# Attention inner loops of the two-stream layer: float32r row-max transpose, paired deferral of the value matmuls, and full 128-row blocks in neighborhood attention

A Trainium2 kernel in Tile, reviewed for correctness before it was run.

## The reference

~~~python
import jax, jax.numpy as jnp
from jax import lax
import numpy as np
D_MODEL = 1024
BATCH = 1
SEQ = 128
DEPTH = 2
DEC_BATCH = 1
DEC_SEQ = 1024
PAST_LEN = 128
GRID_W = 64
HEAD_DIM = 64
CONV_CH = D_MODEL // 4
CONV_K = 31
ATTN_W = (D_MODEL - CONV_CH) // 2
GQA_HEADS = ATTN_W // HEAD_DIM
GQA_KV_HEADS = GQA_HEADS // 3
GQA_GROUP = GQA_HEADS // GQA_KV_HEADS
NA_HEADS = ATTN_W // HEAD_DIM
D_FF = 4 * D_MODEL
NA_WIN_R = 8
NA_WIN_C = 16
NA_CB = 16
NA_KC = NA_CB + NA_WIN_C
Q_BLOCK = 128
ROPE_THETA = 10000.0
EPS = 1e-6
NEG_INF = -1e30
kernel_name = 'hybrid_conv_gqa_natten_prefix_dit'
def _rms(x, g):
    xf = x.astype(jnp.float32)
    y = xf * lax.rsqrt(jnp.mean(xf * xf, axis=-1, keepdims=True) + EPS)
    return (y * g.astype(jnp.float32)).astype(x.dtype)
def _layer_norm(x, g, b):
    xf = x.astype(jnp.float32)
    mu = jnp.mean(xf, axis=-1, keepdims=True)
    var = jnp.mean(jnp.square(xf - mu), axis=-1, keepdims=True)
    y = (xf - mu) * lax.rsqrt(var + EPS)
    return (y * g.astype(jnp.float32) + b.astype(jnp.float32)).astype(x.dtype)
def _modulation(cvec, w, b):
    m = (jax.nn.silu(cvec) @ w + b)[:, None, :]
    return jnp.split(m, 6, axis=-1)
def _axial_rope(x):
    n = x.shape[1]
    t = jnp.arange(n)
    positions = ((t // GRID_W).astype(jnp.float32), (t % GRID_W).astype(jnp.float32))
    half = HEAD_DIM // 2
    quarter = half // 2
    inv = 1.0 / (ROPE_THETA ** (jnp.arange(quarter, dtype=jnp.float32) * 2.0 / half))
    xf = x.astype(jnp.float32)
    parts = []
    for axis_i, p in enumerate(positions):
        seg = xf[..., axis_i * half:(axis_i + 1) * half]
        ang = p[:, None] * inv[None, :]
        cos = jnp.cos(ang)[None, :, None, :]
        sin = jnp.sin(ang)[None, :, None, :]
        s1, s2 = seg[..., :quarter], seg[..., quarter:]
        parts.append(s1 * cos - s2 * sin)
        parts.append(s2 * cos + s1 * sin)
    return jnp.concatenate(parts, axis=-1).astype(x.dtype)
def _blocked_attention(q, k, v):
    B, Lq, Hkv, G, Dh = q.shape
    nb = Lq // Q_BLOCK
    qb = jnp.moveaxis(q.reshape(B, nb, Q_BLOCK, Hkv, G, Dh), 1, 0)
    scale = Dh ** -0.5
    def one(qblk):
        s = jnp.einsum('bqhgd,bkhd->bhgqk', qblk, k, preferred_element_type=jnp.float32) * scale
        p = jax.nn.softmax(s, axis=-1).astype(v.dtype)
        return jnp.einsum('bhgqk,bkhd->bqhgd', p, v)
    out = lax.map(one, qb)
    return jnp.moveaxis(out, 0, 1).reshape(B, Lq, Hkv * G * Dh)
def _neighborhood_attention(q, k, v, kc, vc, rpb):
    B, S, H, Dh = q.shape
    rows = S // GRID_W
    wr = min(NA_WIN_R, rows)
    ncb = GRID_W // NA_CB
    qg = q.reshape(B, rows, ncb, NA_CB, H, Dh)
    kg = k.reshape(B, rows, GRID_W, H, Dh)
    vg = v.reshape(B, rows, GRID_W, H, Dh)
    m = np.arange(ncb)
    qcols = m[:, None] * NA_CB + np.arange(NA_CB)[None, :]
    kb = np.clip(m * NA_CB - NA_WIN_C // 2, 0, GRID_W - NA_KC)
    kcols = kb[:, None] + np.arange(NA_KC)[None, :]
    cs = np.clip(qcols - NA_WIN_C // 2, 0, GRID_W - NA_WIN_C)
    col_mask = (kcols[:, None, :] >= cs[..., None]) & (kcols[:, None, :] < cs[..., None] + NA_WIN_C)
    col_off = np.clip(kcols[:, None, :] - qcols[..., None] + NA_WIN_C - 1, 0, 2 * NA_WIN_C - 2)
    col_bias = rpb.astype(jnp.float32)[:, :, col_off]
    scale = Dh ** -0.5
    def one_row(r):
        rs = jnp.clip(r - wr // 2, 0, rows - wr)
        kr = lax.dynamic_slice_in_dim(kg, rs, wr, axis=1)[:, :, kcols]
        vr = lax.dynamic_slice_in_dim(vg, rs, wr, axis=1)[:, :, kcols]
        qr = lax.dynamic_index_in_dim(qg, r, axis=1, keepdims=False)
        row_off = rs + jnp.arange(wr) - r + NA_WIN_R - 1
        bias = jnp.take(col_bias, row_off, axis=1).transpose(0, 2, 3, 1, 4)
        s_loc = jnp.einsum('bmqhd,bamkhd->bhmqak', qr, kr, preferred_element_type=jnp.float32) * scale + bias[None]
        s_loc = jnp.where(col_mask[None, None, :, :, None, :], s_loc, NEG_INF)
        s_loc = s_loc.reshape(B, H, ncb, NA_CB, wr * NA_KC)
        s_ctx = jnp.einsum('bmqhd,bkhd->bhmqk', qr, kc, preferred_element_type=jnp.float32) * scale
        p = jax.nn.softmax(jnp.concatenate([s_loc, s_ctx], axis=-1), axis=-1).astype(v.dtype)
        p_loc = p[..., :wr * NA_KC].reshape(B, H, ncb, NA_CB, wr, NA_KC)
        p_ctx = p[..., wr * NA_KC:]
        return (jnp.einsum('bhmqak,bamkhd->bmqhd', p_loc, vr)
                + jnp.einsum('bhmqk,bkhd->bmqhd', p_ctx, vc))
    out = lax.map(one_row, jnp.arange(rows))
    return jnp.moveaxis(out, 0, 1).reshape(B, S, H * Dh)
def _conv_module(u, dw_w, dw_b, ln_g, ln_b):
    a, g = jnp.split(u, 2, axis=-1)
    h = a * jax.nn.sigmoid(g)
    h = lax.conv_general_dilated(h, dw_w[:, None, :], window_strides=(1,),
                                 padding=[(CONV_K // 2, CONV_K // 2)],
                                 dimension_numbers=('NWC', 'WIO', 'NWC'),
                                 feature_group_count=CONV_CH) + dw_b
    return jax.nn.silu(_layer_norm(h, ln_g, ln_b))
def _layer(x, mod, lw, ctx):
    (n1, n2, w_in, dw_w, dw_b, ln_g, ln_b, aqg, akg, nqg, nkg, rpb, w_out, w1, w2) = lw
    sh1, sc1, g1, sh2, sc2, g2 = mod
    B, L, _ = x.shape
    h = _rms(x, n1) * (1 + sc1) + sh1
    sizes = [2 * CONV_CH, GQA_HEADS * HEAD_DIM, GQA_KV_HEADS * HEAD_DIM, GQA_KV_HEADS * HEAD_DIM,
             NA_HEADS * HEAD_DIM, NA_HEADS * HEAD_DIM, NA_HEADS * HEAD_DIM]
    idx = [int(s) for s in np.cumsum(sizes)[:-1]]
    u_conv, qa, ka, va, qn, kn, vn = jnp.split(h @ w_in, idx, axis=-1)
    a_out = _conv_module(u_conv, dw_w, dw_b, ln_g, ln_b)
    qa = _rms(qa.reshape(B, L, GQA_HEADS, HEAD_DIM), aqg)
    ka = _rms(ka.reshape(B, L, GQA_KV_HEADS, HEAD_DIM), akg)
    va = va.reshape(B, L, GQA_KV_HEADS, HEAD_DIM)
    qn = _rms(qn.reshape(B, L, NA_HEADS, HEAD_DIM), nqg)
    kn = _rms(kn.reshape(B, L, NA_HEADS, HEAD_DIM), nkg)
    vn = vn.reshape(B, L, NA_HEADS, HEAD_DIM)
    if ctx is None:
        b_out = _blocked_attention(qa.reshape(B, L, GQA_KV_HEADS, GQA_GROUP, HEAD_DIM), ka, va)
        c_out = _blocked_attention(qn[:, :, :, None, :], kn, vn)
        new_ctx = (ka, va, kn, vn)
    else:
        ck_a, cv_a, ck_n, cv_n = ctx
        qa = _axial_rope(qa)
        ka = _axial_rope(ka)
        b_out = _blocked_attention(qa.reshape(B, L, GQA_KV_HEADS, GQA_GROUP, HEAD_DIM),
                                   jnp.concatenate([ka, ck_a], axis=1),
                                   jnp.concatenate([va, cv_a], axis=1))
        c_out = _neighborhood_attention(qn, kn, vn, ck_n, cv_n, rpb)
        new_ctx = None
    x = x + g1 * (jnp.concatenate([a_out, b_out, c_out], axis=-1) @ w_out)
    h = _rms(x, n2) * (1 + sc2) + sh2
    x = x + g2 * (jnp.square(jax.nn.relu(h @ w1)) @ w2)
    return x, new_ctx
def setup_inputs(seed: int = 0) -> dict:
    key = jax.random.key(seed)
    ks = jax.random.split(key, 32)
    f32 = jnp.float32
    nrm = lambda k, shape, s: jax.random.normal(k, shape, f32) * s
    D = D_MODEL
    in_w = 2 * CONV_CH + (GQA_HEADS + 2 * GQA_KV_HEADS) * HEAD_DIM + 3 * NA_HEADS * HEAD_DIM
    return {
        'x_prompt': nrm(ks[0], (BATCH, SEQ, D), 1.0),
        'x_sample': nrm(ks[1], (DEC_BATCH, DEC_SEQ, D), 1.0),
        'cache_attn_k': nrm(ks[2], (DEC_BATCH, DEPTH, PAST_LEN, GQA_KV_HEADS, HEAD_DIM), 1.0),
        'cache_attn_v': nrm(ks[3], (DEC_BATCH, DEPTH, PAST_LEN, GQA_KV_HEADS, HEAD_DIM), 1.0),
        'cache_na_k': nrm(ks[4], (DEC_BATCH, DEPTH, PAST_LEN, NA_HEADS, HEAD_DIM), 1.0),
        'cache_na_v': nrm(ks[5], (DEC_BATCH, DEPTH, PAST_LEN, NA_HEADS, HEAD_DIM), 1.0),
        'c': nrm(ks[6], (DEC_BATCH, D), 1.0),
        'c_ctx': nrm(ks[7], (D,), 1.0),
        'ada_w': nrm(ks[8], (DEPTH, D, 6 * D), 0.5 * D ** -0.5),
        'ada_b': nrm(ks[9], (DEPTH, 6 * D), 0.02),
        'norm1_g': 1.0 + nrm(ks[10], (DEPTH, D), 0.05),
        'norm2_g': 1.0 + nrm(ks[11], (DEPTH, D), 0.05),
        'w_in': nrm(ks[12], (DEPTH, D, in_w), D ** -0.5),
        'conv_dw_w': nrm(ks[13], (DEPTH, CONV_K, CONV_CH), CONV_K ** -0.5),
        'conv_dw_b': nrm(ks[14], (DEPTH, CONV_CH), 0.02),
        'conv_ln_g': 1.0 + nrm(ks[15], (DEPTH, CONV_CH), 0.05),
        'conv_ln_b': nrm(ks[16], (DEPTH, CONV_CH), 0.02),
        'attn_q_g': 1.0 + nrm(ks[17], (DEPTH, HEAD_DIM), 0.05),
        'attn_k_g': 1.0 + nrm(ks[18], (DEPTH, HEAD_DIM), 0.05),
        'na_q_g': 1.0 + nrm(ks[19], (DEPTH, HEAD_DIM), 0.05),
        'na_k_g': 1.0 + nrm(ks[20], (DEPTH, HEAD_DIM), 0.05),
        'na_rpb': nrm(ks[21], (DEPTH, NA_HEADS, 2 * NA_WIN_R - 1, 2 * NA_WIN_C - 1), 0.5),
        'w_out': nrm(ks[22], (DEPTH, D, D), D ** -0.5),
        'mlp_w1': nrm(ks[23], (DEPTH, D, D_FF), D ** -0.5),
        'mlp_w2': nrm(ks[24], (DEPTH, D_FF, D), D_FF ** -0.5),
    }
def reference(x_prompt, x_sample, cache_attn_k, cache_attn_v, cache_na_k, cache_na_v, c, c_ctx,
              ada_w, ada_b, norm1_g, norm2_g, w_in, conv_dw_w, conv_dw_b, conv_ln_g, conv_ln_b,
              attn_q_g, attn_k_g, na_q_g, na_k_g, na_rpb, w_out, mlp_w1, mlp_w2):
    xp = x_prompt
    xs = x_sample
    ak, av, nk, nv = [], [], [], []
    for l in range(DEPTH):
        lw = (norm1_g[l], norm2_g[l], w_in[l], conv_dw_w[l], conv_dw_b[l], conv_ln_g[l], conv_ln_b[l],
              attn_q_g[l], attn_k_g[l], na_q_g[l], na_k_g[l], na_rpb[l], w_out[l], mlp_w1[l], mlp_w2[l])
        mod_ctx = _modulation(c_ctx[None, :], ada_w[l], ada_b[l])
        xp, (k_a, v_a, k_n, v_n) = _layer(xp, mod_ctx, lw, None)
        ak.append(k_a)
        av.append(v_a)
        nk.append(k_n)
        nv.append(v_n)
        mod_lat = _modulation(c, ada_w[l], ada_b[l])
        ctx = (cache_attn_k[:, l], cache_attn_v[:, l], cache_na_k[:, l], cache_na_v[:, l])
        xs, _ = _layer(xs, mod_lat, lw, ctx)
    new_attn_k = jnp.stack(ak, axis=1)
    new_attn_v = jnp.stack(av, axis=1)
    new_na_k = jnp.stack(nk, axis=1)
    new_na_v = jnp.stack(nv, axis=1)
    return (xp, xs, new_attn_k, new_attn_v, new_na_k, new_na_v)
_drawn_inputs = setup_inputs
def setup_inputs(seed=0):
    import zlib
    import numpy as np
    out = dict(_drawn_inputs(seed))
    spreads = {}
    factors = {'cache_attn_k': 8.0,
     'cache_attn_v': 8.0,
     'cache_na_k': 4.127,
     'cache_na_v': 3.272,
     'conv_dw_b': 8.0,
     'conv_ln_g': 7.632,
     'conv_ln_b': 8.0,
     'attn_q_g': 8.0,
     'na_q_g': 8.0,
     'na_rpb': 45.872}
    for name, (base, spread) in spreads.items():
        noise = np.random.default_rng([zlib.crc32(name.encode()), seed]).standard_normal(out[name].shape)
        drawn = base * np.exp(spread * noise) if base else spread * noise
        out[name] = __import__('jax').numpy.asarray(drawn.astype(out[name].dtype))
    for name, factor in factors.items():
        out[name] = (out[name] * factor).astype(out[name].dtype)
    return out
~~~

## The kernel before

This version passed the check below.

Parts that the change does not touch are left out, as marked.

~~~python
from contextlib import ExitStack
from functools import partial
from itertools import chain
import numpy as np
import concourse.bass as bass
import concourse.tile as tile
from concourse import mybir
from concourse._compat import with_exitstack
from concourse.masks import make_identity
F32 = mybir.dt.float32
F32R = mybir.dt.float32r
ACTF = mybir.ActivationFunctionType
ALU = mybir.AluOpType
AX = mybir.AxisListType
D = 1024
NS = 1024
NP = 128
NT = NS + NP
KT = D // 128
DEPTH = 2
CONV_K = 31
DH = 64
EPS = 1e-6
NEG = -1e30
SEGS = [(0, 512), (512, 512), (1024, 128), (1024, 64), (1088, 64)]
HT, HH = 576, 288
ARENA = 229344 - 64 * NT
EARLY, LEAD = 8, 3
POOL_TAPS = 22
GPOOL = 6
SCAN = 12
CW = NS + 15 + NP
STEPS = {"A5": 1, "VN": 3}
NORM_WAYS = "vmpvmpvm"
def f32(ap):
    return ap.bitcast(F32)
@with_exitstack
def hybrid_step(ctx, tc, I, O, depth=DEPTH):
    nc = tc.nc
    pers = ctx.enter_context(tc.tile_pool(name="pers", bufs=1))
    dram = ctx.enter_context(tc.tile_pool(name="dram", bufs=1, space=bass.MemoryType.DRAM))
    psum = ctx.enter_context(tc.tile_pool(name="psum", bufs=1, space=bass.MemoryType.PSUM))
    N_S, N_T, N_U = 18, 18, 19
    count = [0]
    def nm(p):
        count[0] += 1
        return f"{p}{count[0]}"
    def S(shape, dt=F32, n="s"):
        return pers.tile([128] + list(shape), dt, tag="S", bufs=N_S, name=nm(n))
    def T(shape, dt=F32, n="t"):
        return pers.tile([128] + list(shape), dt, tag="T", bufs=N_T, name=nm(n))
    def U(shape, dt=F32, n="u"):
        return pers.tile([128] + list(shape), dt, tag="U", bufs=N_U, name=nm(n))
    def V(shape, n="v"):
        return pers.tile([128] + list(shape), F32, tag="V", bufs=24, name=nm(n))
    def h_views():
        out = {si: tuple([HA[c + k // 2][:, k % 2 * 512:k % 2 * 512 + 512] for k in range(KT)] for c in two)
               for si, two in enumerate(((4, 8), (0, 12)))}
        out[2] = tuple([HA[8 * x + k][:, 1024:NT] for k in range(KT)] for x in range(2))
        return out
    def c_block(x, kt, t):
        return HA[8 * t + 4 * x + kt // 2][:, kt % 2 * HT:kt % 2 * HT + HT]
    def c_put(si, kt, o, n):
        if si < 2:
            return [tuple(c_block(x, kt, si)[:, o:o + n] for x in range(2)) + (slice(0, n),)]
        return [tuple(c_block(x, kt, t)[:, 512:HT] for x in range(2)) + (slice(64 * t, 64 * t + 64),) for t in range(2)]
    def P(n="ps"):
        return psum.tile([128, 512], F32, tag="p", bufs=8, name=nm(n))
    mm = nc.tensor.matmul
    def act(out, in_, func, scale=1.0, bias=0.0, **k):
        nc.scalar.activation(out=out, in_=in_, func=func, scale=scale, bias=bias, **k)
    def acopy(out, in_):
        nc.scalar.copy(out, in_)
    def tt(out, a, b, op, eng=None):
        (eng or nc.vector).tensor_tensor(out=out, in0=a, in1=b, op=op)
    def stt(out, a, s, b, op0, op1):
        nc.vector.scalar_tensor_tensor(out=out, in0=a, scalar=s, in1=b, op0=op0, op1=op1)
    def ts(out, a, s1, op0, s2=None, op1=None):
        k = {} if op1 is None else {"op1": op1}
        nc.vector.tensor_scalar(out=out, in0=a, scalar1=s1, scalar2=s2, op0=op0, **k)
    ident = pers.tile([128, 128], F32, name="ident")
    ones = pers.tile([128, 128], F32, name="ones")
    eps = pers.tile([128, 1], F32, name="eps")
    colmask = pers.tile([128, 64], F32, name="colmask")
    HA, HF = ([nc.alloc_sbuf_tensor_at(f"{n}{i}", [128, NT], dt, offset=ARENA + 4 * NT * i)[:, :] for i in range(16)]
              for n, dt in (("HA", F32R), ("HF", F32)))
    silc = pers.tile([128, KT, 2], F32, name="silc")
    vecs, gains, mod, A1, A2 = {}, {}, {}, {}, {}
    for l in range(depth):
        vecs[l] = pers.tile([128, 132], F32, name=f"vecs{l}")
        mod[l] = pers.tile([128, 2, 48], F32, name=f"mod{l}")
        A1[l] = pers.tile([128, 2, KT], F32, name=f"A1_{l}")
        A2[l] = pers.tile([128, 2, KT], F32, name=f"A2_{l}")
    dx = [dram.tile([128, KT, NT], F32, name=f"dx{l}") for l in range(depth)]
    dy = [dram.tile([128, KT, NT], F32, name=f"dy{l}") for l in range(depth)]
    sd = [dram.tile([EARLY, 128, 2 * HT], F32, name=f"sd{l}") for l in range(depth)]
    hd = [dram.tile([7, 16, 128, HT], F32, name=f"hd{l}") for l in range(depth)]
    X = {}
# ... lines 99 to 108 left out
    def load(out, in_, eng=None):
        (eng or nc.sync).dma_start(out=out, in_=in_)
    stores = []
    def store(out, in_):
        stores.append([3, out, in_])
    def flush(every=False):
        for x in stores:
            x[0] -= 1
        while stores and (every or stores[0][0] <= 0):
            _, out, in_ = stores.pop(0)
            load(out, in_)
    def split(raw, hi, lo, eng=None):
        acopy(hi, raw)
        tt(lo, raw, f32(hi), ALU.subtract, eng)
    def rsq_start(q, y, m):
# ... lines 124 to 136 left out
    def modulation(l, groups, first=False):
        todo = [(r, k) for r in groups for k in range(KT)]
        ready = []
        def fetch():
            if todo:
                r, k = todo.pop(0)
                if first:
                    if k % 2 == 0:
# ... lines 145 to 152 left out
                for c in range(r * 2048, (r + 1) * 2048, 512):
                    aw = T([512], n="aw")
                    load(aw, I["ada_w"][l, k * 128:(k + 1) * 128, c:c + 512])
                    four.append(aw)
                ready.append(four)
        for _ in range(6 if first else 1):
            fetch()
        if first:
            ps = P("psmod")
            nc.vector.memset(ps, 0.0)
            yield
            fetch()
            fetch()
        yield
        for r in groups:
            if not first:
                ps = P("psmod")
                nc.vector.memset(ps, 0.0)
                yield
            for k in range(KT):
                aw = ready.pop(0)
                for j in range(4):
                    mm(ps[32 * j:32 * j + 2, :], silc[:, k, :], aw[j], start=(k == 0), stop=(k == KT - 1))
                if not first:
                    fetch()
                yield
            mt = T([512], n="mt")
            nc.vector.tensor_copy(mt, ps)
            yield
            pt = P("psmt")
            for b in range(4):
                nc.tensor.transpose(pt[:, b * 128:(b + 1) * 128], mt[:, b * 128:(b + 1) * 128], ident)
            ptv = pt.rearrange("p (b j x) -> p j b x", b=4, j=4, x=32)
            for s in range(2):
                tt(mod[l][:, s, r * 16:(r + 1) * 16].rearrange("p (j b) -> p j b", j=4), ptv[:, :, :, s],
# ... lines 188 to 199 left out
    class Norm:
        def __init__(self, si, engines=(nc.gpsimd, nc.vector)):
            self.si, self.n = si, SEGS[si][1]
            self.acc, self.engines = [], engines
        def add(self, k):
            x = xs(k, self.si)
            room = T if self.n > 128 else U
            if len(self.acc) < 2:
                a = room([self.n], n="nacc")
                act(like(self.si, a), x, ACTF.Square)
                self.acc.append(a)
            else:
                sq = room([self.n], n="nsq")
                act(like(self.si, sq), x, ACTF.Square)
                tt(self.acc[k % 2], self.acc[k % 2], sq, ALU.add, self.engines[k % 2])
        def rstd(self):
            tt(self.acc[0], self.acc[0], self.acc[1], ALU.add)
            yield
            ps = P("psn")
            mm(ps[:, 0:self.n], ones, self.acc[0], start=True, stop=True)
            room = T if self.n > 128 else U
            y = room([self.n], n="rstd")
# ... lines 222 to 224 left out
            self.rstd_all = y
            self.acc = None
    def norm_out(parts, hi, lo):
        late = None
        for k in range(KT):
            way, jobs, c = NORM_WAYS[k], [], 0
            for si, rb, A, B in parts:
                n = SEGS[si][1]
                t = (T if n > 128 else U)([n], n="nx")
                jobs.append((t, hi[k][:, c:c + n], lo[k][:, c:c + n], xs(k, si), rb, A[:, k:k + 1], B[:, k:k + 1], partial(like, si)))
                c += n
            for t, _, _, x, rb, a, _, see in jobs:
                if way == "p":
                    tt(see(t), x, see(rb), ALU.mult, nc.gpsimd)
                else:
                    stt(see(t), x, a, see(rb), ALU.mult, ALU.mult)
            if late is not None:
                late()
            for t, h, _, _, _, a, b, _ in jobs:
                act(h if way == "v" else t, t, ACTF.Identity, scale=a if way == "p" else 1.0, bias=b)
                if way != "v":
                    acopy(h, t)
            def late(way=way, jobs=jobs):
                for t, h, l, _, _, _, b, _ in jobs:
                    if way == "v":
                        stt(l, t, b, f32(h), ALU.add, ALU.subtract)
                    else:
                        tt(l, t, f32(h), ALU.subtract, nc.gpsimd)
            if k == KT - 1:
                late()
            if k % 2:
                yield
# ... lines 257 to 264 left out
    def x_in(si, xt, nrm):
        n = SEGS[si][1]
        for k in range(KT):
            ps = P("psx")
            for i in range(n // 128):
                nc.tensor.transpose(ps[:, i * 128:(i + 1) * 128], xt(i, k), ident)
            nc.vector.tensor_copy(xs(k, si), like(si, ps[:, 0:n]))
            nrm.add(k)
            if k % 2:
                yield
    def prologue(pr):
        nc.scalar.preload_act_table_set("natural_log_exp_and_others")
        make_identity(nc, ident)
        nc.vector.memset(ones, 1.0)
        nc.vector.memset(eps, EPS)
        cc = U([KT, 2], n="cc")
        xt = [S([1024], n="xt") for _ in range(4)]
        for i in range(4):
            load(xt[i], I["x_sample"][i * 128:(i + 1) * 128, :])
        load(cc, I["cc"])
        load(vecs[0], I["vecs"][0])
        xh = [HF[8 + i][:, 0:1024] for i in range(4)]
        for i in range(4):
            load(xh[i], I["x_sample"][(i + 4) * 128:(i + 5) * 128, :])
        xp = [T([512], n="xtp") for _ in range(2)]
        for b in range(2):
            load(xp[b], I["x_prompt"][:, b * 512:(b + 1) * 512])
        m0 = modulation(0, [0], True)
        next(m0)
        sg = U([KT, 2], n="sg")
# ... lines 295 to 314 left out
        for _ in range(2):
            next(m0)
        pr.prep(nc.gpsimd)
        for _ in range(2):
            pr.fetch()
# ... lines 320 to 324 left out
        run(m0)
        first = norm1(pr.L, 0, norms[0], True)
        next(first)
        pr.prep()
# ... lines 329 to 332 left out
        yield
        yield from together(norm1(pr.L, 2, norms[2], True), norm1(pr.L, 1, norms[1], True))
    COLS = {"V0": [(0, 128), (256, 128)], "V1": [(128, 128), (384, 128)], "VN": [(2048, 256)]}
    for i in range(6):
        COLS[f"A{i}"] = [(512 + 256 * i, 256)]
    ORDER = ["V0", "V1", "A0", "A1", "A2", "A3", "A4", "A5", "VN"]
    GROUPS = [(0, 2), (2, 2), (4, 2), (6, 2), (8, 1)]
    def heads4(a, nt):
        return a.rearrange("p t (h d) -> p t h d", d=64)
    def head_stats(x, nt):
        n = nt * (x.shape[2] // 64)
        sq = T([nt, x.shape[2]], n="sq")
        act(sq, x, ACTF.Square)
        ss = V([n], "ss")
        nc.vector.tensor_reduce(out=ss, in_=sq.rearrange("p t (h d) -> p (t h) d", d=64), op=ALU.add, axis=AX.X)
        y = V([n], "y")
        rsq_start(ss, y, DH)
        return x, nt, n, ss, y
    def head_norm(x, nt, n, ss, y):
        rsq_end(ss, y, V([n], "nt"), DH)
        w = x.shape[2]
        xn = T([nt, w], n="xn")
        tt(heads4(xn, nt), heads4(x, nt), y.rearrange("p (t h) -> p t h", t=nt).unsqueeze(3).to_broadcast([128, nt, w // 64, 64]), ALU.mult)
        return xn
    class Layer:
        pass
    def make_layer(l):
        L = Layer()
        L.l, L.unit, L.step, L.prepared, L.tabs = l, -1, -1, False, None
        L.dd = {c: dram.tile([128, 9, n * 128], F32, name=f"dd{c}_{l}")
                for c, n in (("A0", 4), ("A1", 4), ("A2", 2), ("A3", 4), ("A4", 4), ("A5", 2))}
        L.dv = {c: dram.tile([128, 9, n * 64], F32, name=f"dv{c}_{l}") for c, n in (("A2", 2), ("A5", 2), ("VN", 4))}
        return L
    def layer_tables(l):
        g4 = pers.tile([128, 4, 64], F32, tag="gains", bufs=1, name=nm("gains"))
        gains[l] = g4
        load(g4, I["gains"][l:l + 1].to_broadcast([128, 4, 64]))
        cost, sint = T([8, DH], n="cost"), T([8, DH], n="sint")
        load(cost, I["cost"])
# ... lines 372 to 376 left out
        for i in range(2):
            g = gains[l][:, i, :]
            ct, st = tabs[0][i], tabs[1][i]
            nc.gpsimd.tensor_tensor(out=ct, in0=cost, in1=g.unsqueeze(1).to_broadcast([128, 8, 64]), op=ALU.mult)
            for s in range(2):
                def half(a, h):
                    return a.rearrange("p t (x s i) -> p t x s i", x=2, s=2)[:, :, :, h, :]
                gs = g.rearrange("p (x s i) -> p x s i", x=2, s=2)[:, :, 1 - s, :].unsqueeze(1).to_broadcast([128, 8, 2, 16])
                nc.gpsimd.tensor_tensor(out=half(st, s), in0=half(sint, s), in1=gs, op=ALU.mult)
        yield tabs
    def swapped(a, h):
        return a.rearrange("p (h x s i) -> p h x s i", x=2, s=2, i=16)[:, :, :, h, :]
    def gain(o, xn, i, nt, L):
        nh = xn.shape[2] // 64
        g = gains[L.l][:, i, :].unsqueeze(1).unsqueeze(1).to_broadcast([128, nt, nh, 64])
        nc.gpsimd.tensor_tensor(out=heads4(o, nt), in0=heads4(xn, nt), in1=g, op=ALU.mult)
    def post_rope(L, c, t, nt, xn, o):
        parts = [(0, 4, 0)] if c == "A0" else [(0, 2, 0), (128, 2, 1)]
# ... lines 395 to 496 left out
    OFFS = [(0, 0, 512), (1, 512, 512), (2, NS + 15, 128)]
# ... lines 498 to 615 left out
    def conv_all(L):
# ... lines 617 to 619 left out
        for si, o, n in OFFS:
# ... lines 621 to 646 left out
            for j in range(2):
                a = L.acc[j][:, o:o + n]
                act(a, a, ACTF.Identity, scale=cvec(l, 1, j), bias=cvec(l, 2, j))
                yield
# ... lines 651 to 657 left out
    def conv_out(L):
        yield from L.conv
        for si, o, n in OFFS:
            for j in range(2):
                a = L.acc[j][:, o:o + n]
                for chi, clo, c in c_put(si, j, 0, n):
                    acopy(chi, a[:, c])
                    yield
                    tt(clo, a[:, c], f32(chi), ALU.subtract)
                    yield
        L.acc = None
    class Box:
        pass
    def trans4(srcs):
        ps = P("pstr")
        for j, a in enumerate(srcs):
            nc.tensor.transpose(ps[:, j * 128:(j + 1) * 128], a, ident)
        return ps
    def dup(L, kind, h):
# ... lines 677 to 679 left out
    def kv_load(L, kind, p, ck, cv):
        out = []
        v, vp, vc = S([8, 128], n="v"), U([128], n="vp"), U([128], n="vc")
        for j in range(2):
            h = 2 * p + j
# ... lines 685 to 687 left out
            for d in range(2):
                load(b.cd[:, d * 64:(d + 1) * 64], ck[:, h, :])
            c = slice(j * 64, (j + 1) * 64)
            b.v, b.vp, b.vc = v[:, :, c], vp[:, c], vc[:, c]
            out.append(b)
        src = L.dv["A2"] if kind == "ka" else L.dv["A5"] if p == 0 else L.dv["VN"][:, :, (p - 1) * 128:p * 128]
        load(v, src[:, 0:8, :])
        load(vp, src[:, 8, :])
        load(vc.rearrange("p (h d) -> p h d", h=2), cv[:, 2 * p:2 * p + 2, :])
        return out
    def k_build(b, with_max):
        b.k1 = S([NT], F32R, n="k1")
        b.kp = U([128], F32R, n="kp")
        if with_max:
            b.k2 = S([NT], F32R, n="k2")
            acopy(b.k2[64:65, :], ones[64:65, 0:1].to_broadcast([1, NT]))
        for srcs, dst in (
            ([b.kd[:, i] for i in range(4)], [(b.k1, 0, 512)]),
            ([b.kd[:, i] for i in range(4, 8)], [(b.k1, 512, 512)]),
            ([b.cd, b.kd[:, 8]], [(b.k1, 1024, 128), (b.kp, 0, 128)]),
        ):
            ps = trans4(srcs)
            c = 0
            for t, o, n in dst:
                acopy(t[:, o:o + n], ps[:, c:c + n])
                if with_max and t is b.k1:
                    acopy(b.k2[0:64, o:o + n], ps[0:64, c:c + n])
                c += n
            yield
# ... lines 717 to 729 left out
    def q_begin(t, n):
        ps = trans4([t[:, i] for i in range(n)])
        q1 = (T if n > 1 else U)([n * 128], F32R, n="q1")
        acopy(q1, ps[:, 0:n * 128])
        return ps, q1
    def q_end(ps, q1, n, whole):
# ... lines 736 to 739 left out
    def limit(bias, on):
        v = bias.rearrange("p (r k) -> p r k", k=64)
        if on:
            nc.gpsimd.memset(v[64:128, 2, :], NEG)
            nc.gpsimd.memset(v[0:64, 10, :], NEG)
        else:
            nc.gpsimd.tensor_copy(v[64:128, 2, :], v[64:128, 16, :])
    class Direct:
        def __init__(self, L, kt, si, o, kb):
            self.L, self.kt, self.si, self.o, self.kb = L, kt, si, o, kb
        def score(self, ps, q, k):
            mm(ps, q[0], k, start=True, stop=False)
            mm(ps, q[1], k, start=False, stop=True)
        def scores_prompt(self, qs):
            ps = P("pssp")
            self.p, self.nmx = [], []
            for j in range(2):
                self.score(ps[:, j * 128:(j + 1) * 128], qs[j], self.kb[j].kp)
            for j in range(2):
                mx = V([1], "mx")
                nc.vector.tensor_reduce(out=mx, in_=ps[:, j * 128:(j + 1) * 128], op=ALU.max, axis=AX.X, negate=True)
                self.p.append(U([128], n="pp"))
                self.nmx.append(mx)
            self.blocks = [(0, 128, [b.vp for b in self.kb])]
            self.src = [ps[:, j * 128:(j + 1) * 128] for j in range(2)]
        def scores_na(self, qs, t, bias):
            edge = t < 2 or t > 5
            r0 = 0 if t < 2 else (8 if t > 5 else 2 * t - 4)
            nr = 6 if edge else 7
            o = (t % 4) * 128
            na = nr * 64
            n = na + 256
            if t in (2, 6):
                for x in bias:
                    limit(x, t == 2)
            pb = P("psb")
            self.p, self.nmx = [], []
            jobs, todo = [], []
            def pair(base, step, m):
                return bass.AP(base.tensor, base.offset, [list(base.ap[0]), [step, 2], [1, m]])
            for j in range(2):
                q = [x[:, o:o + 128] for x in qs[j]]
                k1, bf = self.kb[j].k1, bias[j]
                p = S([n], n="p")
                pa = P("psa")
                b = pb[:, j * 256:(j + 1) * 256]
                d0 = r0 - 2 * t + 6
                k0 = (r0 + nr) * 64
                z = (d0 + nr) * 64
                main = [(pa[:, 0:na], q, k1[:, r0 * 64:k0])]
                rest = [(b, q, pair(k1[:, k0:k0 + 128], NS - k0, 128))]
                bb = pair(bf[:, z:z + 128], 14 * 64 - z, 128)
                parts = [(p[:, 0:na], pa[:, 0:na], bf[:, d0 * 64:d0 * 64 + na]),
                         (p[:, na:n].rearrange("p (a b) -> p a b", a=2), b.rearrange("p (a b) -> p a b", a=2), bb)]
                todo += main + rest if j == 0 else rest + main
                jobs.append(parts if j == 0 else parts[::-1])
                self.p.append(p)
            for x in todo:
                self.score(*x)
            for parts in jobs:
                mx, nmx = V([2], "mx"), V([1], "nmx")
                for i, (d, s, bi) in enumerate(parts):
                    nc.vector.tensor_tensor_reduce(out=d, in0=s, in1=bi, op0=ALU.add, op1=ALU.max, scale=1.0, scalar=-3.0e38,
                                                   accum_out=mx[:, i:i + 1])
                nc.vector.tensor_reduce(out=nmx, in_=mx, op=ALU.max, axis=AX.X, negate=True)
                self.nmx.append(nmx)
            def v(i, k=128):
                return [b.v[0:k, i, :] for b in self.kb]
            vc = [x.vc for x in self.kb]
            self.blocks = [(128 * i, 128, v(r0 // 2 + i)) for i in range(4)]
            self.blocks += [(512, 128, vc)] if edge else [(576, 128, vc), (512, 64, v(t + 2, 64))]
            self.src = self.p
        def exps(self):
            self.sm = V([2], "sm")
            for j in range(2):
                act(self.p[j], self.src[j], ACTF.Exp, bias=self.nmx[j], accum_out=self.sm[:, j:j + 1])
            self.src = None
        def transposes(self):
            r = V([2], "rs")
            nc.vector.reciprocal(out=r, in_=self.sm)
            self.r = U([128], n="r")
            nc.gpsimd.tensor_copy(self.r.rearrange("p (j d) -> p j d", j=2), r.unsqueeze(2).to_broadcast([128, 2, 64]))
            nb = len(self.blocks)
            self.at = {}
            groups = [[(j, i) for i in range(4)] for j in range(2)] if nb > 4 else []
            groups.append([(j, i) for i in range(4 if nb > 4 else 0, nb) for j in range(2)])
            for g, jobs in enumerate(groups):
                ps = P("pspt")
                pt = (T if nb > 1 else U)([len(jobs) * 128] if nb > 1 else [128], n="pt") if nb > 1 else None
                if pt is None:
                    pts = [U([128], n="pt") for _ in jobs]
                runs = []
                for x, (j, i) in enumerate(jobs):
                    o, n, _ = self.blocks[i]
                    c = slice(x * 128, (x + 1) * 128)
                    nc.tensor.transpose(ps[0:n, c], self.p[j][:, o:o + n], ident)
                    self.at[j, i] = pt[0:n, c] if pt is not None else pts[x]
                    if runs and runs[-1][1] == n and pt is not None:
                        runs[-1][2] = x + 1
                    else:
                        runs.append([x, n, x + 1])
                for a, n, b in runs:
                    c = slice(a * 128, b * 128)
                    (nc.vector.tensor_copy if g == 0 and nb > 1 else nc.scalar.copy)(pt[0:n, c] if pt is not None else pts[a], ps[0:n, c])
            self.p = None
        def pv(self):
            ps = P("pspv")
            nb = len(self.blocks)
            for i, (_, _, v) in enumerate(self.blocks):
                for j in range(2):
                    mm(ps[64 * j:64 * j + 64, 0:128], v[j], self.at[j, i], start=(i == 0), stop=(i == nb - 1))
            nc.tensor.transpose(ps[:, 128:256], self.r, ident)
            self.rb = U([128], n="rb")
            acopy(self.rb, ps[:, 128:256])
            self.ps = ps
            self.at = None
        def end(self):
            L, kt = self.L, self.kt
            cc = U([128], n="cc")
            tt(cc, self.ps[:, 0:128], self.rb, ALU.mult)
            for chi, clo, c in c_put(self.si, kt, self.o, 128):
                acopy(chi, cc[:, c])
                tt(clo, cc[:, c], f32(chi), ALU.subtract, nc.gpsimd)
    def gqa(L):
        l = L.l
        units = [(p, si) for p in range(3) for si in range(2)]
        qd, qp, qs = {}, {}, {}
        kb = kv_load(L, "ka", 0, I["cache_attn_k"][l], I["cache_attn_v"][l])
        def load_q(u):
            p, si = units[u]
# ... lines 870 to 872 left out
        def prep(u):
            p, si = units[u]
            ps, q1 = q_begin(qd[u][0], 4)
            yield
            ps2, q12 = q_begin(qd[u][1], 4)
            qs[u] = [q_end(ps, q1, 4, False)]
            yield
            qs[u].append(q_end(ps2, q12, 4, False))
            del qd[u], ps, ps2
            if u + 1 < len(units):
                load_q(u + 1)
            mx = [V([4, 3], "mx") for _ in range(2)]
            nmx = []
            def down(j):
                n = V([4], "nmx")
                nc.vector.tensor_reduce(out=n, in_=mx[j], op=ALU.max, axis=AX.X, negate=True)
                nmx.append(n)
            def spread(j):
                ps = P("psnm")
                for qt in range(4):
                    mm(ps[64:65, qt * 128:(qt + 1) * 128], nmx[j][:, qt:qt + 1], ident, start=True, stop=True)
                acopy(qs[u][j][1][64:65, :], ps[64:65, :])
            todo = [(j, qt, b) for j in range(2) for qt in range(4) for b in range(3)]
            n = 0
            while todo:
                for _ in range(24 * (n + 1) // SCAN - 24 * n // SCAN):
                    j, qt, b = todo.pop(0)
                    ps = P("psm")
                    mm(ps[:, 0:384], qs[u][j][0][:, qt * 128:(qt + 1) * 128], kb[(2 * p + j) // 3].k1[:, b * 384:(b + 1) * 384],
                       start=True, stop=True)
                    nc.vector.tensor_reduce(out=mx[j][:, qt, b:b + 1], in_=ps[:, 0:384], op=ALU.max, axis=AX.X)
                n += 1
                if n == SCAN // 2 + 1:
                    down(0)
# ... lines 907 to 912 left out
        def prompt(p):
# ... lines 914 to 916 left out
            yield
            q = [q_end(*st[j], 1, True) for j in range(2)]
            yield
            yield
            d = Direct(L, 2 + p, 2, 0, [kb[(2 * p + j) // 3] for j in range(2)])
            d.scores_prompt(q)
            yield
# ... lines 924 to 928 left out
            yield
            d.pv()
            yield
            d.end()
        def end(u, acc, R):
            p, si = units[u]
            yield
            yield
            ps = P("pssum")
            for j in range(2):
                mm(ps[64 * j:64 * j + 64, :], ones[:, 0:64], R[:, j, :], start=True, stop=True)
            r, t = T([512], n="rr"), T([512], n="rt")
            act(r, ps, ACTF.Ln)
# ... lines 942 to 945 left out
            stt(r, t, 2.0, r, ALU.add, ALU.mult)
            tt(t, acc, r, ALU.mult)
            chi, clo, _ = c_put(si, 2 + p, 0, 512)[0]
            acopy(chi, t)
            yield
            yield
            tt(clo, t, f32(chi), ALU.subtract, nc.gpsimd)
        load_q(0)
        yield
        for b in kb:
            yield from k_build(b, True)
        yield from prep(0)
        yield
        ending, late = iter(()), None
        for u, (p, si) in enumerate(units):
            L.unit = u
            nxt = prep(u + 1) if u + 1 < len(units) else iter(())
            pg = prompt(p) if si == 1 else iter(())
            acc = P("psacc")
            R = S([2, 512], n="R")
            pts = {}
            kbs = [kb[(2 * p + j) // 3] for j in range(2)]
            def pv(kt, acc, pt, kbs, R, pts):
                for j in range(2):
                    v = kbs[j].v[:, kt, :] if kt < 8 else kbs[j].vc
                    mm(acc[64 * j:64 * j + 64, :], v, pt[:, j, :], start=(kt == 0), stop=(kt == 8))
                if kt:
                    tt(R, pts[0] if kt == 1 else R, pt, ALU.add, nc.gpsimd if kt <= GPOOL else nc.vector)
            def side():
                next(pg, None)
                next(ending, None)
                next(nxt, None)
            for kt in range(9):
                pt = S([2, 512], n="pt")
                for j in range(2):
                    q1, q2 = qs[u][j]
                    ps = P("psst")
                    mm(ps, kbs[j].k1[:, kt * 128:(kt + 1) * 128], q1, start=True, stop=False)
                    mm(ps, kbs[j].k2[0:65, kt * 128:(kt + 1) * 128], q2[0:65], start=False, stop=True)
                    act(pt[:, j, :], ps, ACTF.Exp)
                pts[kt] = pt
                side()
                yield
                if late:
                    late()
                late = partial(pv, kt, acc, pt, kbs, R, pts)
                side()
                yield
            run(nxt)
            run(pg)
            run(ending)
            ending = end(u, acc, R)
            del qs[u]
        late()
        L.pend = ending
    def natten(L):
        l = L.l
        kb, qd, qs, qp, bias = {}, {}, {}, {}, {}
        units = [(p, si) for p in range(3) for si in range(2)]
        def load_bias(m):
            t = S([17 * 64], n="bias")
            bias[m] = t
            for i in range(2):
                load(t[64 * i:64 * i + 64, 0:14 * 64], I["rpb"][l, m, :, 1 - i:15 - i, :].rearrange("q r k -> q (r k)"))
        def end_bias(m):
            v = bias[m].rearrange("p (r k) -> p r k", k=64)
            g = nc.gpsimd
            g.tensor_tensor(out=v[:, 0:14, :], in0=v[:, 0:14, :], in1=colmask.unsqueeze(1).to_broadcast([128, 14, 64]), op=ALU.add)
            g.memset(v[:, 14:16, :], 0.0)
            g.tensor_copy(v[64:128, 16, :], v[64:128, 2, :])
# ... lines 1016 to 1021 left out
        def loads(u):
            loaded.add(u)
            p, si = units[u]
            if si == 0:
                kb[p] = kv_load(L, "kn", p, I["cache_na_k"][l], I["cache_na_v"][l])
                for j in range(2):
                    load_bias(2 * p + j)
            load_q(u)
        def prep(u):
            p, si = units[u]
            if si == 0:
                for j in range(2):
                    end_bias(2 * p + j)
                    yield from k_build(kb[p][j], False)
            out = []
            for j in range(2):
                st = q_begin(qd[u][j], 4)
                yield
                out.append(q_end(*st, 4, True))
            qs[u] = out
            del qd[u]
            if si == 1:
                st = [q_begin(qp[p][j], 1) for j in range(2)]
                yield
                qp[p] = [q_end(*st[j], 1, True) for j in range(2)]
            done.add(u)
        def preps():
            for u in range(1, len(units)):
                while u not in loaded:
                    yield
                yield from prep(u)
# ... lines 1053 to 1055 left out
        loads(1)
        L.prepared = True
        yield
        steps = []
        for u, (p, si) in enumerate(units):
            for t in ((0, 1, 2, 3), (4, 5, 6, 8, 7))[si]:
                steps.append((u, t))
        live = {}
        side = preps()
        for i in range(len(steps) + 3):
            if i < len(steps):
                u, t = steps[i]
                p, si = units[u]
                while u not in done:
                    next(side)
            if i < len(steps):
                d = Direct(L, 5 + p, si if t < 8 else 2, (t % 4) * 128, kb[p])
                if t < 8:
                    d.scores_na(qs[u], t, [bias[2 * p + j] for j in range(2)])
                else:
                    d.scores_prompt(qp[p])
                d.exps()
                live[i] = d
            if i - 3 in live:
                live.pop(i - 3).end()
            next(side, None)
            if i - 1 in live:
                live[i - 1].transposes()
            if i - 2 in live:
                live[i - 2].pv()
            next(side, None)
            if i < len(steps) and t % 4 == 2 and u + 2 < len(units):
                loads(u + 2)
            L.step = i
            yield
    def attention(L, proj, fill, op, out):
        g = gqa(L)
        c = next(proj)
        while c:
            for _ in range(STEPS[c]):
                if L.unit < 0:
                    next(g)
            c = next(proj, None)
        while L.unit < 0:
            next(g)
        tail = conv_out(L)
        n = natten(L)
        for i, _ in enumerate(g):
            if i % 2:
                next(tail, None)
            next(fill, None)
            if L.unit == 5 and (not L.prepared or i in (6 * 18 - 5, 6 * 18 - 2)):
                next(n)
        run(tail)
# ... lines 1110 to 1195 left out
    OPS = ["B11", "B21", "B22", "T1", "T2", "T3", "T4"]
    ENDS = ("P2", "P4", "P3")
    PRODUCTS = {"P1": ("A11", "B11"), "P2": ("A12", "B21"), "P3": ("S4", "B22"), "P4": ("A22", "T4"),
                "P5": ("S1", "T1"), "P6": ("S2", "T2"), "P7": ("S3", "T3")}
    def ha(o, i, at=HA):
        return at[o + i // 2][:, i % 2 * HT:i % 2 * HT + HT]
    def block(L, b, i):
# ... lines 1203 to 1307 left out
    def mlp(L, M, pre, fill, last):
# ... lines 1309 to 1445 left out
        NG = 16
# ... lines 1447 to 1496 left out
        TO = {"P2": (0, 0), "P1": (0, 0), "P6": (0, 1), "P7": (4, 1), "P4": (4, 0), "P5": (4, 1), "P3": (0, 1)}
# ... lines 1498 to 1569 left out
    def begin_layer(l):
        L = make_layer(l)
        L.h, L.ready = {}, set()
        return L
    with tc.manual_schedule():
        L = begin_layer(0)
# ... lines 1576 to 1579 left out
        for l in range(depth):
# ... lines 1581 to 1600 left out
            N = begin_layer(l + 1)
# ... lines 1602 to 1652 left out
            L = N
# ... lines 1654 to 1699 left out
_OUTS = {
# ... lines 1701 to 1707 left out
def build(arrays, **kw):
    import concourse.bacc as bacc
    nc = bacc.Bacc("TRN2", target_bir_lowering=False, num_devices=1)
    ins = {n: nc.dram_tensor(f"in_{n}", a.shape, F32, kind="ExternalInput").ap() for n, a in arrays.items()}
    outs = {n: nc.dram_tensor(f"out_{n}", s, F32, kind="ExternalOutput").ap() for n, s in _OUTS.items()}
# ... lines 1713 to 1730 left out
~~~

## The change

The change cuts TensorE and evacuation cost in both attention branches. In GQA the negated row maxima are written as float32r pairs and transposed by a float32r matmul against a float32r identity, and the value matmuls are issued in pairs while the running sum keeps its one-trip delay. In neighborhood attention the nine-row windows get a 64-column gap filled with the mask value, so every probability block is 128 wide and each group leaves PSUM in a single copy. One U slot is given up to hold the new identity.

~~~diff
--- before.py
+++ after.py
@@ -39,9 +39,9 @@
     nc = tc.nc
     pers = ctx.enter_context(tc.tile_pool(name="pers", bufs=1))
     dram = ctx.enter_context(tc.tile_pool(name="dram", bufs=1, space=bass.MemoryType.DRAM))
     psum = ctx.enter_context(tc.tile_pool(name="psum", bufs=1, space=bass.MemoryType.PSUM))
-    N_S, N_T, N_U = 18, 18, 19
+    N_S, N_T, N_U = 18, 18, 18
     count = [0]
     def nm(p):
         count[0] += 1
         return f"{p}{count[0]}"
@@ -50,10 +50,10 @@
     def T(shape, dt=F32, n="t"):
         return pers.tile([128] + list(shape), dt, tag="T", bufs=N_T, name=nm(n))
     def U(shape, dt=F32, n="u"):
         return pers.tile([128] + list(shape), dt, tag="U", bufs=N_U, name=nm(n))
-    def V(shape, n="v"):
-        return pers.tile([128] + list(shape), F32, tag="V", bufs=24, name=nm(n))
+    def V(shape, n="v", dt=F32):
+        return pers.tile([128] + list(shape), dt, tag="V", bufs=24, name=nm(n))
     def h_views():
         out = {si: tuple([HA[c + k // 2][:, k % 2 * 512:k % 2 * 512 + 512] for k in range(KT)] for c in two)
                for si, two in enumerate(((4, 8), (0, 12)))}
         out[2] = tuple([HA[8 * x + k][:, 1024:NT] for k in range(KT)] for x in range(2))
@@ -78,8 +78,9 @@
     def ts(out, a, s1, op0, s2=None, op1=None):
         k = {} if op1 is None else {"op1": op1}
         nc.vector.tensor_scalar(out=out, in0=a, scalar1=s1, scalar2=s2, op0=op0, **k)
     ident = pers.tile([128, 128], F32, name="ident")
+    identr = pers.tile([128, 128], F32R, name="identr")
     ones = pers.tile([128, 128], F32, name="ones")
     eps = pers.tile([128, 1], F32, name="eps")
     colmask = pers.tile([128, 64], F32, name="colmask")
     HA, HF = ([nc.alloc_sbuf_tensor_at(f"{n}{i}", [128, NT], dt, offset=ARENA + 4 * NT * i)[:, :] for i in range(16)]
@@ -274,8 +275,9 @@
                 yield
     def prologue(pr):
         nc.scalar.preload_act_table_set("natural_log_exp_and_others")
         make_identity(nc, ident)
+        acopy(identr, ident)
         nc.vector.memset(ones, 1.0)
         nc.vector.memset(eps, EPS)
         cc = U([KT, 2], n="cc")
         xt = [S([1024], n="xt") for _ in range(4)]
@@ -759,17 +761,18 @@
                 mx = V([1], "mx")
                 nc.vector.tensor_reduce(out=mx, in_=ps[:, j * 128:(j + 1) * 128], op=ALU.max, axis=AX.X, negate=True)
                 self.p.append(U([128], n="pp"))
                 self.nmx.append(mx)
-            self.blocks = [(0, 128, [b.vp for b in self.kb])]
+            self.blocks = [(0, [b.vp for b in self.kb])]
             self.src = [ps[:, j * 128:(j + 1) * 128] for j in range(2)]
         def scores_na(self, qs, t, bias):
             edge = t < 2 or t > 5
             r0 = 0 if t < 2 else (8 if t > 5 else 2 * t - 4)
             nr = 6 if edge else 7
             o = (t % 4) * 128
             na = nr * 64
-            n = na + 256
+            gap = 0 if edge else 64
+            n = na + 256 + gap
             if t in (2, 6):
                 for x in bias:
                     limit(x, t == 2)
             pb = P("psb")
@@ -780,8 +783,10 @@
             for j in range(2):
                 q = [x[:, o:o + 128] for x in qs[j]]
                 k1, bf = self.kb[j].k1, bias[j]
                 p = S([n], n="p")
+                if gap:
+                    nc.gpsimd.memset(p[:, 576:640], NEG)
                 pa = P("psa")
                 b = pb[:, j * 256:(j + 1) * 256]
                 d0 = r0 - 2 * t + 6
                 k0 = (r0 + nr) * 64
@@ -789,9 +794,9 @@
                 main = [(pa[:, 0:na], q, k1[:, r0 * 64:k0])]
                 rest = [(b, q, pair(k1[:, k0:k0 + 128], NS - k0, 128))]
                 bb = pair(bf[:, z:z + 128], 14 * 64 - z, 128)
                 parts = [(p[:, 0:na], pa[:, 0:na], bf[:, d0 * 64:d0 * 64 + na]),
-                         (p[:, na:n].rearrange("p (a b) -> p a b", a=2), b.rearrange("p (a b) -> p a b", a=2), bb)]
+                         (pair(p[:, na:na + 128], 128 + gap, 128), b.rearrange("p (a b) -> p a b", a=2), bb)]
                 todo += main + rest if j == 0 else rest + main
                 jobs.append(parts if j == 0 else parts[::-1])
                 self.p.append(p)
             for x in todo:
@@ -802,13 +807,13 @@
                     nc.vector.tensor_tensor_reduce(out=d, in0=s, in1=bi, op0=ALU.add, op1=ALU.max, scale=1.0, scalar=-3.0e38,
                                                    accum_out=mx[:, i:i + 1])
                 nc.vector.tensor_reduce(out=nmx, in_=mx, op=ALU.max, axis=AX.X, negate=True)
                 self.nmx.append(nmx)
-            def v(i, k=128):
-                return [b.v[0:k, i, :] for b in self.kb]
+            def v(i):
+                return [b.v[:, i, :] for b in self.kb]
             vc = [x.vc for x in self.kb]
-            self.blocks = [(128 * i, 128, v(r0 // 2 + i)) for i in range(4)]
-            self.blocks += [(512, 128, vc)] if edge else [(576, 128, vc), (512, 64, v(t + 2, 64))]
+            self.blocks = [(128 * i, v(r0 // 2 + i)) for i in range(4)]
+            self.blocks += [(512, vc)] if edge else [(512, v(t + 2)), (640, vc)]
             self.src = self.p
         def exps(self):
             self.sm = V([2], "sm")
             for j in range(2):
@@ -827,26 +832,22 @@
                 ps = P("pspt")
                 pt = (T if nb > 1 else U)([len(jobs) * 128] if nb > 1 else [128], n="pt") if nb > 1 else None
                 if pt is None:
                     pts = [U([128], n="pt") for _ in jobs]
-                runs = []
                 for x, (j, i) in enumerate(jobs):
-                    o, n, _ = self.blocks[i]
+                    o = self.blocks[i][0]
                     c = slice(x * 128, (x + 1) * 128)
-                    nc.tensor.transpose(ps[0:n, c], self.p[j][:, o:o + n], ident)
-                    self.at[j, i] = pt[0:n, c] if pt is not None else pts[x]
-                    if runs and runs[-1][1] == n and pt is not None:
-                        runs[-1][2] = x + 1
-                    else:
-                        runs.append([x, n, x + 1])
-                for a, n, b in runs:
-                    c = slice(a * 128, b * 128)
-                    (nc.vector.tensor_copy if g == 0 and nb > 1 else nc.scalar.copy)(pt[0:n, c] if pt is not None else pts[a], ps[0:n, c])
+                    nc.tensor.transpose(ps[:, c], self.p[j][:, o:o + 128], ident)
+                    self.at[j, i] = pt[:, c] if pt is not None else pts[x]
+                    if pt is None:
+                        acopy(pts[x], ps[:, c])
+                if pt is not None:
+                    (nc.vector.tensor_copy if g == 0 else nc.scalar.copy)(pt, ps[:, 0:len(jobs) * 128])
             self.p = None
         def pv(self):
             ps = P("pspv")
             nb = len(self.blocks)
-            for i, (_, _, v) in enumerate(self.blocks):
+            for i, (_, v) in enumerate(self.blocks):
                 for j in range(2):
                     mm(ps[64 * j:64 * j + 64, 0:128], v[j], self.at[j, i], start=(i == 0), stop=(i == nb - 1))
             nc.tensor.transpose(ps[:, 128:256], self.r, ident)
             self.rb = U([128], n="rb")
@@ -883,16 +884,16 @@
                 load_q(u + 1)
             mx = [V([4, 3], "mx") for _ in range(2)]
             nmx = []
             def down(j):
-                n = V([4], "nmx")
-                nc.vector.tensor_reduce(out=n, in_=mx[j], op=ALU.max, axis=AX.X, negate=True)
+                n = V([4, 2], "nmx", F32R)
+                nc.vector.tensor_reduce(out=n, in_=mx[j].unsqueeze(2).to_broadcast([128, 4, 2, 3]), op=ALU.max, axis=AX.X, negate=True)
                 nmx.append(n)
             def spread(j):
                 ps = P("psnm")
                 for qt in range(4):
-                    mm(ps[64:65, qt * 128:(qt + 1) * 128], nmx[j][:, qt:qt + 1], ident, start=True, stop=True)
-                acopy(qs[u][j][1][64:65, :], ps[64:65, :])
+                    mm(ps[0:2, qt * 128:(qt + 1) * 128], nmx[j][:, qt, :], identr, start=True, stop=True)
+                acopy(qs[u][j][1][64:65, :], ps[0:1, :])
             todo = [(j, qt, b) for j in range(2) for qt in range(4) for b in range(3)]
             n = 0
             while todo:
                 for _ in range(24 * (n + 1) // SCAN - 24 * n // SCAN):
@@ -955,21 +956,22 @@
         for b in kb:
             yield from k_build(b, True)
         yield from prep(0)
         yield
-        ending, late = iter(()), None
+        ending, late, adding = iter(()), [], None
         for u, (p, si) in enumerate(units):
             L.unit = u
             nxt = prep(u + 1) if u + 1 < len(units) else iter(())
             pg = prompt(p) if si == 1 else iter(())
             acc = P("psacc")
             R = S([2, 512], n="R")
             pts = {}
             kbs = [kb[(2 * p + j) // 3] for j in range(2)]
-            def pv(kt, acc, pt, kbs, R, pts):
+            def pv(kt, acc, pt, kbs):
                 for j in range(2):
                     v = kbs[j].v[:, kt, :] if kt < 8 else kbs[j].vc
                     mm(acc[64 * j:64 * j + 64, :], v, pt[:, j, :], start=(kt == 0), stop=(kt == 8))
+            def total(kt, pt, R, pts):
                 if kt:
                     tt(R, pts[0] if kt == 1 else R, pt, ALU.add, nc.gpsimd if kt <= GPOOL else nc.vector)
             def side():
                 next(pg, None)
@@ -985,19 +987,25 @@
                     act(pt[:, j, :], ps, ACTF.Exp)
                 pts[kt] = pt
                 side()
                 yield
-                if late:
-                    late()
-                late = partial(pv, kt, acc, pt, kbs, R, pts)
+                if len(late) == 2 or kt == 0:
+                    while late:
+                        late.pop(0)()
+                if adding:
+                    adding()
+                late.append(partial(pv, kt, acc, pt, kbs))
+                adding = partial(total, kt, pt, R, pts)
                 side()
                 yield
             run(nxt)
             run(pg)
             run(ending)
             ending = end(u, acc, R)
             del qs[u]
-        late()
+        adding()
+        for x in late:
+            x()
         L.pend = ending
     def natten(L):
         l = L.l
         kb, qd, qs, qp, bias = {}, {}, {}, {}, {}
~~~

## The check

The check is the build for the chip, then a run in the instruction-level simulator with its race detector on. The run must end, and the outputs must be finite and agree with the reference within bounds. The ways it can end:

A. it passes
B. a data race: two accesses to the same memory (SBUF, PSUM or DRAM) that nothing orders, a PSUM bank conflict among them
C. a semaphore race: a wait that different increments can meet, or an increment or clear that is not ordered with a wait and can change what the wait sees
D. deadlock or hang: instructions wait on each other for ever, whether the build finds the cycle, the simulator stops, or the run times out
E. NaN or inf turns up in an output or on the way
F. wrong values: finite, but they differ from the reference by more than the check allows
G. a read of memory that was never written or still holds another tile's data, or an access out of bounds
H. the build refuses the kernel: no space, an operand or instruction that the hardware rules do not allow, or a check of the builder such as low-precision accumulation
I. the chip stops the program with an error

## The review, before the run

**Deferred value matmuls (`late`, `adding`).** Tracing `kt`:
- Trip 0 flushes the previous unit's `pv(8)`.
- Trips 2, 4, 6 and 8 flush pairs (0,1), (2,3), (4,5) and (6,7), which leaves `[pv8]`.
- The final `for x in late: x()` drains the last unit. Accumulation into `acc` stays in the order 0..8, so `start`/`stop` remain right.
- `adding` runs one trip late, as before. `total(8)` is emitted in the next unit's trip 0, before the second `side()`.
- `end(u)` yields twice and reads `R` only at trip 1, after both `pv(8)` and `total(8)`.
- `acc` is first written at trip 2 instead of trip 1, so PSUM pressure does not rise.

**S slots (18).** GQA holds `v`, two `k1` and two `k2`, which is 5.
- Before, the peak was 9, at trip 2: 5 + `R` + pt0..2. Now 9 recurs at trips 4, 6 and 8 (5 + `R` + three `pt`).
- In unit 5, visible neighborhood state is at most 6 while building keys, or 7 once step 0's two `p` exist at i=103. That gives at most 16 at the trip-8 exp.
- By the same upper count the old code already reached 16 at i=106, with four `p`. The visible upper count therefore does not grow.

**U slots (19 to 18).** This is the least provable count, because several users are in omitted lines.
- Neighborhood phase, assuming prompt queries and `cd` live in U: 4 per key pair for two pairs, 4 prompt query halves, 2 freshly loaded prompt queries, and about 2 of `r`/`rb`, or about 16.
- Unit 5 of GQA: 4, plus about 6 for the prompt, plus about 6 for the preparation, or about 16.
- Both fit, with little margin.

**SBUF space.** One U slot is 512 B and `identr` is 512 B, so the total is unchanged below `ARENA`. `V([4, 2])` at 32 B is under the existing `V([4, 3])` at 48 B.

**Gap in `p`.** For t=2..5, na=448 and n=768.
- `pair(p[:, 448:576], 192, 128)` writes 448:576 and 640:768. The memset fills 576:640, so every column is written before `exps`.
- For edge tiles the step is 128 and n=640, which is contiguous.
- The gap is outside both max reductions. Its exp is 0, so the `accum_out` sum is unchanged.
- `v(t + 2)` reaches index 7 at most, and its upper 64 loaded rows meet zero weights.
- Blocks at 512 and 640 match the key and context columns. The GpSimd, VectorE and ScalarE accesses to `p` are ordered by tile tracking.

**Transposes.** All groups fill 128 partitions, so `ps[:, 0:len(jobs) * 128]` is fully written before its copy. In the prompt case `acopy(pts[x], ps[:, c])` now alternates with TensorE writes to the same bank. Same-bank accesses by two engines within one PSUM tensor are serialised, so this costs time only.

**Float32r transpose.** `mx[j].unsqueeze(2).to_broadcast([128, 4, 2, 3])` reduced over X gives [128, 4, 2], matching `n`.
- Both matmul operands are produced as F32R.
- The output moves to `ps[0:2]`. This is sensible, since the Trainium skill's PSUM page says float32r matmuls force the full column group.
- Only row 0 is read, and all 512 of its columns are written. Each `start=True` is a complete one-matmul group, so cleared bits lose nothing.
- `acopy` from partition 0 to partition 64 uses quadrant-aligned starts.
- The old code rounded the same value when copying into the F32R row, so precision is equal. A common shift also cancels in the softmax.

**Least trust.** The U count comes first. Next is builder acceptance of a float32r `tensor_reduce` output; the operation is max rather than a sum, and VectorE already writes F32R elsewhere (`clo`).

Chances: A 71%, B 3%, C 1%, D 10%, E 1%, F 3%, G 2%, H 8%, I 1%.

Forecast: A

## The result

The version passed the check. It also gave the right result on a Trainium2 chip.

## Which parts matter

Each of these was run through the same check:

- the change without its part at lines 784 to 810 (from `pa = P("psa")`) of the kernel before: was refused by the build ("AssertionError: custom_op TENSOR_TENSOR_REDUCE_ADD_MAX: free size mismatch: AP[0] has 256 elements per partition, AP[1] has 320 elements per partition /   line 1590, in hybrid_step: attention(L, project(L, pr, pre, fill), fill, op, out) /   line 1117, in attention: for _ in n:")
- the change without its part at lines 893 to 968 (from `mm(ps[64:65, qt * 128:(qt + 1) * 128], nmx[j][:, qt:qt + 1], ident, st`) of the kernel before: was refused by the build ("AssertionError: matmul output partition dimension mismatch: expected 2 (lhsT free dimension), but got 1 /   line 1105, in attention: next(g) /   line 958, in gqa: yield from prep(0)")

## Why

The version passed the build and the simulator with its race detector on, and it gave the right result on the chip. The two runs with a part left out both ended at the build, on shapes. They show that the rest of the change does not build without either of those parts. The rest of this account rests on the code.

**The gap in `p`.** For t = 2 to 5, `na` is 448 and `n` is 768.
- `pair(p[:, na:na + 128], 128 + gap, 128)` writes columns 448:576 and 640:768. `nc.gpsimd.memset(p[:, 576:640], NEG)` fills the hole, so `exps` reads only written columns.
- The part at lines 784 to 810 was left out while `n = na + 256 + gap` stayed. The old slice `p[:, na:n]` then spans 320 columns against 256 scores, which is exactly the mismatch the build reported ("256 elements per partition" against "320 elements per partition").
- With the wider destination but no memset, `exps` would read columns never written in that tile. The simulator refuses this read by `exps`, whether the bytes were never written or are those of an earlier tile. That slip was not run.
- The fill is harmless to the numbers. The gap lies outside both max reductions, its exponential is 0, and `accum_out` gains nothing.
- `v(t + 2)` now supplies 128 rows. Its index is at most 7, and `load(v, src[:, 0:8, :])` loaded those rows, so the upper 64 are finite values times zero. The context moved to `(640, vc)`, matching columns 640:768.

**The row-max transpose.** `n = V([4, 2], "nmx", F32R)` holds every maximum twice, so `nmx[j][:, qt, :]` has two free columns and the output needs two partitions, `ps[0:2, ...]`.
- Without the part at lines 893 to 968, the old one-row output `ps[64:65, ...]` met a two-column operand. The build refused it: "expected 2 (lhsT free dimension), but got 1".
- Only row 0 is read afterwards, by `acopy(qs[u][j][1][64:65, :], ps[0:1, :])`, and the four matmuls fill all 512 columns of it.
- Rounding the maximum is safe. The shift is the same for all keys of a query, and the sum and the value product use the same `pt`.

**The deferred value matmuls.** `if len(late) == 2 or kt == 0` flushes `pv(8)` of the previous unit at trip 0, then pairs at trips 2, 4, 6 and 8.
- The order into `acc` stays 0 to 8, so `start=(kt == 0)` and `stop=(kt == 8)` still bracket one group.
- `end(u, acc, R)` yields twice, so its first read of `R` falls in the first `side()` of the next unit's trip 1. Both `pv(8)` and `total(8)` were emitted in trip 0.
- Dropping `or kt == 0` would leave `pv(8)` queued until trip 1, where the length test flushes it only after `end` had emitted its read of `R` in the first `side()`. The read of `acc` would then hang on the number of yields left. Not run.
- After the last unit, `adding()` and the loop over `late` finish the sums before `L.pend = ending` is used.

**Slots and space.** The U slot given up is 512 B per partition, the size of `identr`. A deadlock over slots is found when the kernel is built, and this one built, so 18 slots suffice.

**What is not settled.** No run shows how much slack remains in S or U. The memset, the `late` conditions and the 18 slots were not removed or altered alone. Nor does any run show why the maxima come in pairs, or whether a float32r output at partition 64 would have been accepted: the refusal shown is about sizes only.

## On a chip

The chip run gave the right result, which confirms the values of that run. In general a simulator pass would leave open how float32r operands round and what zeros the exponential table returns for the masked gap; that rests on nothing shown. PSUM accesses by two engines to one bank and quadrant at the same time raise an error on the chip, by the Trainium skill's page on PSUM, and the result as stated names no such error.

## The review in hindsight

The forecast A was right. Two steps decided it. The column arithmetic of the gap showed that 448:576, 576:640 and 640:768, after the main part's 0:448, cover the whole row before the exponential. The trip count of `late` and `adding` placed `pv(8)` and `total(8)` before the read in `end`. The left-out runs agree with the shape reasoning: the review matched [128, 4, 2] to `n` and the output to `ps[0:2]`, and the build refuses the kernel when the old one-row matmul is put back against the paired maxima.

One step was weaker than it sounds. The U count was given as "about 16" in two phases and rests in part on an assumption about where `cd` lives, in a line not printed. The review said so and ranked it as the place of least trust, with 10% on a deadlock. The build, not that count, closes the question.

## What to carry to other kernels

When an operand is widened or padded, follow it to every consumer: both runs with a part left out were refused because one line kept its old form and its sizes no longer matched. When a region is padded to make a block whole, check that the pad is written before any read, that it stays out of the maxima, and that it meets finite data with zero weight. When accumulating matmuls are deferred, list the flushes trip by trip, across the boundary between units and after the last one, and place each reader of the sum against them.
